# A change to a kernel

A Trainium2 kernel in raw Bass. Each change is traced through the code before it is run; then its result is given, and at the end why.

## The inputs

From the reference program:

~~~python
D_MODEL = 1024
BATCH = 1
SEQ = 256
DEPTH = 2
CHUNK = 64
PLE_DIM = 256
EPS = 1e-6
NEG_INF = -1e30
RET_HEADS = 4
RET_QK_DIM = 64
RET_V_DIM = 128
RET_ROPE_THETA = 10000.0
CA_HEADS = 8
CA_HEAD_DIM = 64
CA_BACK_CHUNKS = 8
CA_MAX_REL = 128
SW_Q_HEADS = 16
SW_KV_HEADS = 2
SW_HEAD_DIM = 64
SW_WINDOW = 128
SW_BACK_CHUNKS = SW_WINDOW // CHUNK - 1
ROPE_THETA = 500000.0
ROPE_DIM = SW_HEAD_DIM // 4
MOE_GROUPS = 4
MOE_EXPERTS_PER_GROUP = 4
MOE_TOP_K = 2
MOE_D_FF = 512
N_EVEN = (DEPTH + 1) // 2
N_ODD = DEPTH // 2
EVEN_IN_WIDTH = 2 * RET_HEADS * RET_QK_DIM + 2 * RET_HEADS * RET_V_DIM + 3 * CA_HEADS * CA_HEAD_DIM
EVEN_MIX_WIDTH = RET_HEADS * RET_V_DIM + CA_HEADS * CA_HEAD_DIM
ODD_IN_WIDTH = (SW_Q_HEADS + 2 * SW_KV_HEADS) * SW_HEAD_DIM
ODD_MIX_WIDTH = SW_Q_HEADS * SW_HEAD_DIM
kernel_name = "hybrid_streaming_retention_chunkattn_swa_hmoe"
~~~

The reference program's inputs, by name, type and shape:

~~~text
x: float32 [1, 256, 1024]
p: float32 [2, 1, 256, 256]
norm_mix: float32 [2, 1024]
norm_ffn: float32 [2, 1024]
norm_ple: float32 [2, 1024]
final_norm: float32 [1024]
even_w_in: float32 [1, 1024, 3072]
even_ret_gn: float32 [1, 512]
even_rel_bias: float32 [1, 8, 257]
even_w_out: float32 [1, 1024, 1024]
odd_w_qkv: float32 [1, 1024, 1280]
odd_b_qkv: float32 [1, 1280]
odd_sinks: float32 [1, 16]
odd_w_out: float32 [1, 1024, 1024]
odd_b_out: float32 [1, 1024]
moe_w_group: float32 [2, 1024, 4]
moe_b_group: float32 [2, 4]
moe_w_router: float32 [2, 1024, 4, 4]
moe_b_router: float32 [2, 4, 4]
moe_w_gate: float32 [2, 4, 4, 1024, 512]
moe_w_up: float32 [2, 4, 4, 1024, 512]
moe_w_down: float32 [2, 4, 4, 512, 1024]
ple_w_proj: float32 [2, 256, 1024]
ple_w_gate: float32 [2, 1024, 1024]
~~~

## The kernel

This version passes the check below. Parts that the changes do not touch are left out, as marked.

~~~python
from contextlib import ExitStack
import numpy as np
import concourse.bass as bass
from concourse import mybir
F32 = mybir.dt.float32
F32R = mybir.dt.float32r
I32 = mybir.dt.int32
ALU = mybir.AluOpType
ACT = mybir.ActivationFunctionType
AX = mybir.AxisListType
P = 128
D = 1024
KD = D // P
SEQ = 256
TT = SEQ // P
EPS = 1e-6
NEG = -1e30
CHUNK = 64
RH, RV = 4, 128
CH = 8
HD = 64
SH, SKV = 16, 2
# ... lines 23 to 26 left out
NE = G * E
FF = 512
KF = FF // P
PD = 256
BLK = 64
SLOTS = 2 * SEQ
LAST = SLOTS - BLK
MAXOV = 8
NSLOT = 9
UN = 4096
# ... lines 37 to 46 left out
def place_units():
    slot, before, landed, second = {}, {}, {}, {}
# ... lines 49 to 53 left out
        landed[n] = firsts[s]
# ... lines 55 to 61 left out
    for l, (u0, after, slots) in enumerate(((U_MOE0, U_HALVES0, BETWEEN_SLOTS), (U_MOE1, U_HALVES1, END_SLOTS))):
# ... lines 63 to 71 left out
def constants():
# ... lines 73 to 77 left out
    first = i < CHUNK
# ... lines 79 to 81 left out
        half = dim // 2
# ... lines 83 to 106 left out
def odd_group(n):
    t, j = divmod(n, 4)
    par, g = divmod(j, SKV)
    return t, g, [8 * g + par + 2 * i for i in range(4)]
OV_STEPS = {"products": ["gate_up", "turned", "y", "scattered"],
            "copies": ["rows", "tanh", "y_out"],
            "vectors": ["spread", "gates", "ag", "act", "first_onehots", "onehots", "hidden", "y_low"]}
# ... lines 114 to 119 stand in the diff
    wg_d = moe_w_gate.rearrange("l g e d f -> (l g e) d f")
    wu_d = moe_w_up.rearrange("l g e d f -> (l g e) d f")
    wd_d = moe_w_down.rearrange("l g e f d -> (l g e) f d")
    with ExitStack() as ctx:
        def sb(name, shape, dt=F32):
            return ctx.enter_context(nc.sbuf_tensor(name, shape, dt))
        named = {}
        def sem(name):
            if name not in named:
                named[name] = ctx.enter_context(nc.semaphore(name))
            return named[name]
        W = sb("weights", [P, NSLOT, UN])
# ... lines 132 to 137 left out
        BR = sb("router_bias", [P, 2, 20])
        SK = sb("sinks", [P, SH])
        ST = sb("norm_stats", [P, 7, 6])
        NSK = sb("minus_sinks", [P, SH])[:, :]
        HALF = sb("minus_half", [P, 8])
        RT = sb("router_temps", [P, 480])
        TBL = sb("block_table", [1, 17 + 2 * MAXOV], I32)
        with nc.sbuf_tensor("arena", [P, 7936], F32) as AR:
            pass
        with nc.sbuf_tensor("rows_split", [P, 2, TT, D], F32R) as HL:
            pass
# ... lines 149 to 155 stand in the diff
        WROW = sb("token_gates", [P, 2, SEQ])[:, :, :]
        PT2 = sb("scatter_onehots", [P, 2, SEQ], F32R)
# ... lines 158 to 164 stand in the diff
        ES = RT[:, 144:176].rearrange("p (t h) -> p t h", t=TT)
        B = [ctx.enter_context(nc.psum_tensor(f"bank{n}", [P, 512], F32)) for n in range(8)]
        XT = XB[:, TT * D:2 * TT * D].rearrange("p (k s) -> p k s", k=KD)
# ... lines 168 to 170 left out
        SCR = W[:, 6:8, :].rearrange("p n u -> p (n u)")
# ... lines 172 to 216 left out
        PINT = ar(3072, 3584).rearrange("p (k s) -> p k s", k=2)
        PIN = ar(3584, 4096).rearrange("p (t n) -> p t n", t=TT)
        THG = ar(0, 2048).rearrange("p (t n) -> p t n", t=TT)
# ... lines 220 to 223 left out
        def tok(t):
            return slice(t * P, (t + 1) * P)
        def quad(bank):
            return bank[:, :].rearrange("p (k s) -> p k s", k=4)
        def h_done(event, t):
            return 4 * event + 2 * t + 2
        def unit(n):
            return W[:, SLOT[n], :]
# ... lines 232 to 247 left out
        def landed(n):
            return sem(f"slot{SLOT[n]}_landed"), LANDED[n]
        def second_landed(n):
            return sem(f"slot{SLOT[n]}_second_landed"), SECOND[n]
        def ov_sem(l, name):
            return sem(f"ov{l}_{name}")
        def ov_wait(engine, l, b, step):
            name, value = ov_count(b, step)
            engine.wait_ge(ov_sem(l, name), value)
        block = ctx.enter_context(nc.Block())
        @block.sync
        def _(sp):
# ... lines 260 to 265 left out
            def put(n, dst, src):
                reusable(n)
                sp.dma_start(dst, src).then_inc(landed(n)[0], 16)
# ... lines 269 to 271 left out
            def rows(n, w, a):
                put(n, unit(n).rearrange("p (k n) -> p k n", k=KD), w[:, a:a + 512].rearrange("(k p) n -> p k n", p=P))
            def paired_rows(n, w, a):
                reusable(n)
                for g in range(SKV):
                    sp.dma_start(unit(n)[64 * g:64 * g + 64, :].rearrange("p (k n) -> p k n", k=KD),
                                 w[512 * g:512 * g + 512, a:a + 512].rearrange("(k p) n -> p k n", p=64))\
                        .then_inc(landed(n)[0], 16)
            def load(srcs, e, m, dst, done):
                s = srcs[m][e]
                if m < 2:
                    sp.dma_start(dst, s.rearrange("(p k) f -> p (k f)", p=P)).then_inc(done, 16)
                else:
                    sp.dma_start(dst.rearrange("p (j n) -> p j n", j=2), s.rearrange("(j p c) d -> p j (c d)", j=2, c=2))\
                        .then_inc(done, 16)
            def experts(l, u0):
                srcs = (wg_d, wu_d, wd_d)
                def load_half(e, m, n, half, done):
                    dst, s = unit(n)[:, half * 2048:(half + 1) * 2048], srcs[m][l * NE + e]
                    if m < 2:
                        src = s.rearrange("(p k) f -> p (k f)", p=P)[:, half * 2048:(half + 1) * 2048]
                    else:
                        src = s[256 * half:256 * half + 256, :].rearrange("(p c) d -> p (c d)", c=2)
                    sp.dma_start(dst, src).then_inc(done, 16)
                def half_reusable(n, half):
                    m = BEFORE[n]
                    before = [(l0, *divmod(m - u, 3)) for l0, u in ((0, U_MOE0), (1, U_MOE1))
                              if m is not None and u <= m < u + 3 * NE]
                    if not before:
                        if half == 0:
                            reusable(n)
                    else:
                        l0, e0, m0 = before[0]
                        done = ("y_halves", "y_ready") if m0 == 2 else ("gate_up_halves", "gate_up_ready")
                        sp.wait_ge(sem(done[half]), NE * l0 + e0 + 1)
                def load_down(e):
                    n = u0 + 3 * e + 2
# ... lines 309 to 321 stand in the diff
                with sp.If(novf > 0):
                    sp.wait_ge(sem("y_ready"), NE * (l + 1))
                    sp.wait_ge(sem("gate_up_ready"), NE * (l + 1))
                    sp.wait_ge(ov_sem(l, "used"), 1)
                    with sp.Fori(0, novf) as b:
                        e = sp.value_load(TBL[0:1, bass.ds(b + (17 + MAXOV), 1)], min_val=0, max_val=NE - 1)
                        sp.wait_ge(ov_sem(l, "used"), b + 1)
                        for m in range(3):
                            load(srcs, e + l * NE, m, W[:, m, :], ov_sem(l, "landed"))
                    sp.wait_ge(sem("moe_ready"), 2 * l + 2)
            sp.dma_start(H[:, 0, :], x[0, 0:P, :]).then_inc(sem("x0_landed"), 16)
            order = [0, 512, 1536, 2048, 2560, 1024]
            for half in range(2):
                sp.dma_start(unit(U_IN).rearrange("p (k n) -> p k n", k=KD)[:, 4 * half:4 * half + 4, :],
                             even_w_in[0][:, order[0]:order[0] + 512].rearrange("(p k) n -> p k n", p=P)
                             [:, 4 * half:4 * half + 4, :]).then_inc((landed(U_IN)[0], sem("first_unit_rest"))[half], 16)
            sp.dma_start(H[:, 1, :], x[0, P:SEQ, :]).then_inc(sem("x1_landed"), 16)
# ... lines 339 to 364 left out
            sp.dma_start(out[0, tok(0), :], OUTB[:, 0, :]).then_inc(sem("stored"), 16)
            sp.wait_ge(sem("out_ready"), 2)
            sp.dma_start(out[0, tok(1), 512:D], OUTB[:, 1, 512:D]).then_inc(sem("stored"), 16)
            sp.wait_ge(sem("out_by_act"), 1)
            sp.dma_start(out[0, tok(1), 0:512], OUTB[:, 1, 0:512]).then_inc(sem("stored"), 16)
            sp.wait_ge(sem("stored"), 48)
        @block.gpsimd
        def _(pool):
# ... lines 373 to 396 left out
            def experts(l):
# ... lines 398 to 407 left out
                pool.wait_ge(sem("moe_ready"), 2 * (l + 1))
# ... lines 409 to 430 left out
        def _(pe):
            def transposes(kn, t, banks):
                if kn == 0:
                    pe.wait_ge(sem(f"x{t}_landed"), 16)
                else:
                    pe.wait_ge(sem("h_updates"), h_done(kn - 1, t))
                for half in range(2):
                    for kk in range(4):
                        mm = pe.transpose(B[banks[half]][:, tok(kk)], H[:, t, 4 * half + kk:D:KD], ident)
                    mm.then_inc(sem("hT_ready"), 1)
# ... lines 441 to 454 left out
            def project_rows(n, t, bank, done, width=512, first=0):
                for half in range(2):
                    project_part(n, t, bank, half, done, width, first)
# ... lines 458 to 600 left out
            def experts(l, u0):
                kn, out, done = 3 * l + 1, (U_OUT0, U_OUT1)[l], f"out{l}_ready"
# ... lines 603 to 626 left out
                pe.matmul(B[2][:, 0:NE], one, M[:, 0, :], start=True, stop=False)
                pe.matmul(B[2][:, 0:NE], one, M[:, 1, :], start=False, stop=True).then_inc(sem("counts_ready"), 1)
                pe.matmul(B[1][:, 0:NE], low, M[:, 0, :], start=True, stop=True)
# ... lines 630 to 639 stand in the diff
                        if t == 1:
                            mm.then_inc(sem("rows_ready"), 1)
                def spread():
                    pe.wait_ge(sem("gates_ready"), l + 1)
                    pe.wait_ge(sem("rows_by_act"), 4 * (l + 1))
                    pe.wait_ge(sem("rows_by_dve"), 4 * (l + 1))
                    for c in range(4):
                        pe.matmul(B[6][:, tok(c)], RT[:, 404 + c:405 + c].to_broadcast([P, P]), ident, start=True, stop=True)
# ... lines 648 to 655 stand in the diff
                            a = k * FF + j * (FF // 2)
                            mm = pe.matmul(bank[j * BLK:(j + 1) * BLK, :].rearrange("p (m f) -> p m f", m=2), rows[:, k, :],
                                           W[:, slots, a:a + FF // 2], start=(k == 0), stop=(k == KD - 1))
                        if k == KD // 2 - 1 and halves is not None:
                            mm.then_inc(halves, 1)
                    return mm
                def turned_back():
# ... lines 663 to 680 stand in the diff
                                           start=start and part == 0, stop=stop and part == 1)
                    return mm
                def pair(n):
                    return slice(SLOT[n], SLOT[n + 1] + 1, SLOT[n + 1] - SLOT[n])
                def wait_unit(n):
                    s, w = landed(n)
                    pe.wait_ge(s, w)
                def wait_second(*ns):
                    for n in ns:
# ... lines 690 to 749 stand in the diff
                with pe.If(novf > 0):
                    pe.wait_ge(sem("ys_low_ready"), NE * (l + 1))
                    pe.drain().then_inc(ov_sem(l, "used"), 1)
                    with pe.Fori(0, novf) as b:
                        pe.wait_ge(ov_sem(l, "landed"), b * 48 + 48)
                        ov_wait(pe, l, b, "rows")
                        gate_up(B[4], XO, slice(0, 2), lambda: None, None).then_inc(ov_sem(l, "products"), 1)
                        ov_wait(pe, l, b, "act")
# ... lines 758 to 804 stand in the diff
                            mm = pe.matmul(B[bank][:, 0:256], XT[:, k, tok(1)], w[:, k, 256 * c:256 * c + 256],
                                           start=(k == 0), stop=(k == KD - 1))
                        mm.then_inc(sem("pg_ready"), 1)
# ... lines 808 to 858 left out
                pe.wait_ge(sem("mix1T_by_dve"), t + 1)
                pe.wait_ge(sem("mix1T_by_act"), t + 1)
            def project_kv(t):
# ... lines 862 to 867 stand in the diff
            project_rows(U_QKV + 1, 0, 5, "qkv_ready")
            xt_ready(3, 1)
            project_kv(1)
# ... lines 871 to 911 left out
        def _(act):
            def squares(kn, t):
                if kn == 0:
                    act.wait_ge(sem(f"x{t}_landed"), 16)
                else:
                    act.wait_ge(sem("h_updates"), h_done(kn - 1, t))
# ... lines 918 to 920 left out
            def xt_evac(kn, t, bank):
                act.wait_ge(sem("hT_ready"), 2 * (2 * kn + t) + 2)
                for kk in range(4):
                    i = act.activation(XT[:, 4 + kk, tok(t)], B[bank][:, tok(kk)], ACT.Copy, scale=NW[:, kn, 4 + kk:5 + kk])
                i.then_inc(sem("xT_by_act"), 1)
# ... lines 926 to 937 left out
            def in_evac(u):
# ... lines 939 to 942 left out
                act.activation(dst[u][:, 1, :], B[2 * (u % 2) + 1][:, :], ACT.Copy, scale=rstd(0, 1)).then_inc(sem("in_by_act"), 1)
# ... lines 944 to 959 left out
            def rg_tanh(t):
                act.wait_ge(sem("in_ready"), 10 + t + 1)
                act.wait_ge(sem("rstd_halved"), 1)
                act.activation(THR[:, t, :], B[2 + t][:, :], ACT.Tanh, scale=HR0[:, t:t + 1]).then_inc(sem("rg_tanh"), 1)
            def mix_evac0(t):
                act.wait_ge(sem("mix0_turned"), t + 1)
                copy(XT[:, 4:8, tok(t)], quad(B[2 * t])).then_inc(sem("mix0T_by_act"), 1)
# ... lines 967 to 993 left out
            def experts(l, u0):
                kn = 3 * l + 1
                for t in range(TT):
# ... lines 997 to 1000 left out
                    act.activation(HSP[0][:, t, :], H[:, t, :], ACT.Copy, scale=rstd(kn, t)).then_inc(sem("hs_high"), 1)
# ... lines 1002 to 1005 left out
                def rows(e, off=None, part=slice(0, KD), done="xe_ready"):
                    if off is None:
                        off = act.value_load(TBL[0:1, e:e + 1], min_val=0, max_val=LAST)
                    if NE * l + e >= 2:
                        act.wait_ge(sem("gate_up_ready"), NE * l + e - 1)
                    copy(XE[:, e % 2, part], XS[:, part, bass.ds(off, BLK)]).then_inc(sem(done), 1)
                def rows_evac(k):
# ... lines 1013 to 1030 stand in the diff
                def step(e):
                    v = NE * l + e
                    if e < NE:
# ... lines 1034 to 1040 stand in the diff
                        act.wait_ge(sem("y_ready"), v)
                        if e >= 3:
                            act.wait_ge(sem("sc_done"), (NE - 1) * l + e - 2)
                        copy(YS[:, (e - 1) % 2, :], B[7 if e < NE else 4][:, :]).then_inc(sem("ys_ready"), 1)
# ... lines 1045 to 1047 left out
                novf = act.value_load(TBL[0:1, 16:17], min_val=0, max_val=MAXOV - 1)
                with act.If(novf > 0):
                    act.wait_ge(sem("sc_done"), (NE - 1) * (l + 1))
                    with act.Fori(0, novf) as b:
                        off = act.value_load(TBL[0:1, bass.ds(b + 17, 1)], min_val=0, max_val=LAST)
                        act.wait_ge(ov_sem(l, "used"), b + 1)
                        copy(XO, XS[:, :, bass.ds(off, BLK)]).then_inc(ov_sem(l, "copies"), 1)
                        ov_wait(act, l, b, "gate_up")
                        act.activation(TH, B[4][:, 0:256], ACT.Tanh, scale=0.5).then_inc(ov_sem(l, "copies"), 1)
                        ov_wait(act, l, b, "y")
# ... lines 1058 to 1069 stand in the diff
            turned_rows(0, 1)
            gate_tanh(0, 0, 0)
# ... lines 1072 to 1078 stand in the diff
            def q_evac(t, bank):
                act.wait_ge(sem("q1_turned"), 2 * t + 2)
                copy(Q1T[:, 4:8, tok(t)], quad(B[bank])).then_inc(sem("q1T_by_act"), 1)
            def exps1(n):
# ... lines 1083 to 1086 left out
                for i, h in enumerate(heads):
                    act.activation(SC1[n % 2][:, tok(i)], B[4 + n % 2][:, tok(i)], ACT.Exp, bias=SM[:, t, h:h + 1],
                                   scale=HD ** -0.5, accum_out=SM[:, 2 + t, h:h + 1]).then_inc(sem("s1_exp"), 1)
# ... lines 1090 to 1097 left out
            def mix_evac(t):
                act.wait_ge(sem("pv1_ready"), 4 * t + 4)
                copy(XT[:, 1:KD:2, tok(t)], quad(B[1 + 6 * t])).then_inc(sem("mix1T_by_act"), 1)
# ... lines 1101 to 1120 left out
            experts(1, U_MOE1)
            turned_rows(1, 0)
            turned_rows(1, 1)
            gate_tanh(1, 0, 0)
# ... lines 1125 to 1131 stand in the diff
                act.wait_ge(sem("h_updates"), h_done(5, 1) + c)
                act.wait_ge(sem("squares_ready"), 13 + c)
                a, b = (0, 768) if c == 0 else (768, D)
# ... lines 1135 to 1138 left out
            act.activation(OUTB[:, 1, 0:512], OUTB[:, 1, 0:512], ACT.Copy, scale=rstd(6, 1)).then_inc(sem("out_by_act"), 1)
        @block.vector
        def _(dve):
            steps = [0]
            def then(ins):
                steps[0] += 1
                ins.then_inc(sem("dve_steps"), 1)
                dve.wait_ge(sem("dve_steps"), steps[0])
# ... lines 1147 to 1151 left out
            def xt_evac(kn, t, bank):
                dve.wait_ge(sem("hT_ready"), 2 * (2 * kn + t) + 1)
                dve.tensor_tensor(XT[:, 0:4, tok(t)], quad(B[bank]), NW[:, kn, 0:4].unsqueeze(2).to_broadcast([P, 4, P]),
                                  ALU.mult).then_inc(sem("xT_by_dve"), 1)
            def add_rows(t, half, bank):
                hh = H[:, t, half * 512:(half + 1) * 512]
                dve.tensor_tensor(hh, hh, B[bank][:, :], ALU.add).then_inc(sem("h_updates"), 1)
# ... lines 1159 to 1208 left out
            def turned(name, step, dst, evac):
                dve.wait_ge(sem(name), step)
                dve.tensor_copy(dst[:, 0:2, :].rearrange("p c s -> p (c s)"), B[4][:, :]).then_inc(sem(evac), 1)
# ... lines 1212 to 1237 left out
            for par in range(2):
                dve.wait_ge(sem("rs_ready"), par + 1)
# ... lines 1240 to 1284 left out
            def experts(l, u0):
                kn = 3 * l + 1
                def rows_low(t):
                    dve.wait_ge(sem("hs_high"), 2 * l + t + 1)
                    dve.scalar_tensor_tensor(out=HSP[1][:, t, :], in0=H[:, t, :], scalar=rstd(kn, t),
                                             in1=HSP[0][:, t, :].bitcast(F32), op0=ALU.mult, op1=ALU.subtract)\
                        .then_inc(sem("hs_low"), 1)
# ... lines 1292 to 1367 left out
                for t in range(TT):
                    then(dve.tensor_scalar(TMP[:, t, :], IOTA, S2[:, t, :], None, ALU.is_equal))
                    dve.scalar_tensor_tensor(out=PH[:, t, :], in0=IOTA, scalar=S1[:, t, :], in1=TMP[:, t, :],
                                             op0=ALU.is_equal, op1=ALU.add).then_inc(sem("onehots_ready"), 1)
                one = slice(0, 1)
                then(dve.tensor_scalar(OFW, OFF, float(LAST), None, ALU.min))
                dve.tensor_copy(TBL[0:1, 0:NE], OFW[one]).then_inc(sem("table_ready"), 1)
# ... lines 1375 to 1383 left out
                def row_slots(oc, start, first, end, valid, tmp):
                    then(dve.tensor_scalar(oc, start, C[:, C_PM:C_PM + 1], None, ALU.add))
                    dve.tensor_tensor(valid, oc, first, ALU.is_ge)
                    then(dve.tensor_tensor(tmp, oc, end, ALU.is_lt))
                    then(dve.tensor_tensor(valid, valid, tmp, ALU.mult))
# ... lines 1389 to 1396 stand in the diff
                    else:
                        ins.then_inc(done[0], 1)
                        dve.wait_ge(done[0], done[1])
                def slot_gates(par, col, spread=None, gates=None):
                    stepped(dve.scalar_tensor_tensor(out=SPREAD, in0=SROW.rearrange("p c s -> p (c s)"), scalar=col,
                                                     in1=WROW.rearrange("p c s -> p (c s)"), op0=ALU.is_equal, op1=ALU.mult),
                            spread)
                    stepped(dve.tensor_reduce(GATES[:, par:par + 1], SPREAD, AX.X, ALU.add), gates)
                def onehots(par, col, done, first=None):
                    stepped(dve.tensor_scalar(PTMP, SROW[:, 0, :], col, None, ALU.is_equal), first)
                    dve.scalar_tensor_tensor(out=PT2[:, par, :], in0=SROW[:, 1, :], scalar=col, in1=PTMP,
                                             op0=ALU.is_equal, op1=ALU.add).then_inc(done, 1)
                def hidden_rows(par, gu, done):
                    dve.scalar_tensor_tensor(out=US, in0=AG, scalar=GATES[:, par:par + 1], in1=gu[:, 256:512],
                                             op0=ALU.mult, op1=ALU.mult).then_inc(done, 1)
                def low_part(bank, par, done):
                    dve.tensor_tensor(PHT[:, par, :], bank[:, :], YS[:, par, :].bitcast(F32), ALU.subtract).then_inc(done, 1)
                for k in (1, 3, 5, 7):
                    dve.wait_ge(sem("rows_ready"), 8 * l + k + 1)
                    dve.tensor_scalar(XS[:, k, :], B[k][:, :], NW[:, kn, k:k + 1], None, ALU.mult).then_inc(sem("rows_by_dve"), 1)
                dve.wait_ge(sem("srow_copied"), l + 1)
                slot_gates(0, OC[:, 0:1])
                def step(e):
                    v = NE * l + e
                    if 2 <= e < NE:
                        dve.wait_ge(sem("ys_ready"), v - 1)
# ... lines 1423 to 1433 stand in the diff
                        dve.wait_ge(sem("ag_ready"), v + 1)
                        hidden_rows(e % 2, gu, sem("act_ready"))
                        if e >= 2:
                            dve.wait_ge(sem("sc_done"), (NE - 1) * l + e - 1)
                        onehots(e % 2, OC[:, e:e + 1], sem("pt2_ready"))
                    if e < NE - 1:
                        dve.wait_ge(sem("pt2_ready"), v + 1)
                        slot_gates((e + 1) % 2, OC[:, e + 1:e + 2])
                    if e in (3, 5):
                        k = (e - 3) // 2
                        dve.wait_ge(sem("pT_ready"), 2 * l + k + 1)
                        dve.tensor_copy(PINT[:, k, :], B[6][:, SEQ:2 * SEQ]).then_inc(sem("pT_copied"), 1)
# ... lines 1446 to 1472 left out
                dve.tensor_copy(TBL[0:1, 17 + MAXOV:17 + 2 * MAXOV], OVE[one]).then_inc(sem("table_ready"), 1)
# ... lines 1474 to 1476 left out
                for e in (NE - 2, NE - 1):
                    dve.wait_ge(sem("ys_ready"), NE * l + e + 1)
                    low_part(B[7 if e < NE - 1 else 4], e % 2, sem("ys_low_ready"))
                dve.wait_ge(sem("table_ready"), 2 * l + 2)
                novf = dve.value_load(TBL[0:1, 16:17], min_val=0, max_val=MAXOV - 1)
                with dve.If(novf > 0):
                    dve.wait_ge(sem("sc_done"), (NE - 1) * (l + 1))
                    with dve.Fori(0, novf) as b:
                        vector = lambda step: (ov_sem(l, "vectors"), ov_count(b, step)[1])
                        slot_gates(0, OC2[:, bass.ds(b, 1)], vector("spread"), vector("gates"))
                        ov_wait(dve, l, b, "tanh")
                        dve.scalar_tensor_tensor(out=AG, in0=TH, scalar=1.0, in1=B[4][:, 0:256], op0=ALU.add, op1=ALU.mult)\
                            .then_inc(ov_sem(l, "vectors"), 1)
                        ov_wait(dve, l, b, "ag")
# ... lines 1491 to 1497 stand in the diff
                for t in range(TT):
                    dve.wait_ge(sem("moe_ready"), 2 * l + t + 1)
                    for half in range(2):
                        add_rows(t, half, 2 * t + half)
            def update(l, t, half):
# ... lines 1503 to 1516 stand in the diff
            update(0, 0, 0)
# ... lines 1518 to 1524 stand in the diff
            def qkv_add(t, m):
                bank, width = ((4, 5, 0), (6, 7, 1))[t][m], (512, 512, 256)[m]
                dst = KV[:, t, :] if m == 2 else Q1[:, t, 512 * m:512 * m + 512]
# ... lines 1528 to 1530 left out
                return dve.scalar_tensor_tensor(out=dst, in0=B[bank][:, 0:width], scalar=rstd(3, t),
                                                in1=BQ[:, 512 * m:512 * m + width], op0=ALU.mult, op1=ALU.add)\
                    .then_inc(sem("qkv_added"), 1)
            def rotate(t, part):
                dve.wait_ge(sem("qkv_added"), 3 * t + part + 1)
# ... lines 1536 to 1550 left out
            def turned_q(t, bank):
                dve.wait_ge(sem("q1_turned"), 2 * t + 1)
                dve.tensor_copy(Q1T[:, 0:4, tok(t)], quad(B[bank])).then_inc(sem("q1T_by_dve"), 1)
            def turned_k(t, bank):
# ... lines 1555 to 1558 left out
                dve.tensor_copy(K1T[:, :, tok(t)], kt).then_inc(sem("k1T_copied"), 1)
# ... lines 1560 to 1584 left out
            def mix_evac(t):
                dve.wait_ge(sem("pv1_ready"), 4 * t + 2)
                dve.tensor_copy(XT[:, 0:KD:2, tok(t)], quad(B[6 * t])).then_inc(sem("mix1T_by_dve"), 1)
# ... lines 1588 to 1642 left out
                dve.wait_ge(sem("pg_tanh"), 8 + c)
# ... lines 1644 to 1646 left out
                                         op0=ALU.mult, op1=ALU.add).then_inc(sem("h_updates"), 1)
                if c == 0:
                    dve.wait_ge(sem("h_updates"), h_done(5, 1))
# ... lines 1650 to 1656 left out
            dve.wait_ge(sem("h_updates"), h_done(5, 1) + 1)
# ... lines 1658 to 1679 left out
~~~

## The check

Each version is built for the chip and then run in the instruction-level simulator with its race detector on. The run must end, and the outputs must be finite and agree with the reference within bounds. A version can fail by a data race, a semaphore race, a deadlock, NaN or inf, wrong values, a read of memory that it has not written, or a refusal by the build. The simulator fills memory that was never written with NaN and refuses most reads of bytes that still belong to an earlier tile.

## Change 1, to the kernel above

~~~diff
--- before.py
+++ after.py
@@ -114,6 +114,12 @@
 def ov_count(b, step):
     name = next(n for n in OV_STEPS if step in OV_STEPS[n])
     return name, b * len(OV_STEPS[name]) + (OV_STEPS[name].index(step) + 1)
+def gu_bank(e):
+    return e if e < 2 else 4 + e % 2
+def pp_bank(t, half):
+    return (6, 2)[t] + half
+def gate_bank(t, half):
+    return (4, 0)[t] + half
 def build(nc, x, p, norm_mix, norm_ffn, norm_ple, final_norm, even_w_in, even_ret_gn, even_rel_bias, even_w_out,
           odd_w_qkv, odd_b_qkv, odd_sinks, odd_w_out, odd_b_out, moe_w_group, moe_b_group, moe_w_router,
           moe_b_router, moe_w_gate, moe_w_up, moe_w_down, ple_w_proj, ple_w_gate, const, decay, flip, out, rel_rows):
@@ -149,7 +155,9 @@
         XE = sb("expert_rows", [P, 2, KD, BLK])
         YS = sb("expert_outputs", [P, 2, FF], F32R)
         GRIDS = sb("block_grids", [P, 4, 128])
-        XO = sb("overflow_rows", [P, KD, BLK])[:, :, :]
+        XO = XE[:, 0, :, :]
+        ACTO = sb("hidden_turned_odd", [P, KF, BLK])[:, :, :]
+        sb("hidden_turned_rest", [P, KF, BLK])
         sb("rows_split_rest", [P, 1024])
         PHT = sb("gather_onehots", [P, TT, SLOTS], F32R)
         SROW = sb("token_slots", [P, 2, SEQ])[:, :, :]
@@ -158,7 +166,7 @@
         SPREAD = sb("spread_gates", [P, 2 * SEQ])[:, :]
         PTMP = SPREAD[:, 0:SEQ]
         GATES = sb("slot_gates", [P, 2])
-        ACTT = sb("hidden_turned", [P, KF, BLK])[:, :, :]
+        ACTT = (sb("hidden_turned", [P, KF, BLK])[:, :, :], ACTO)
         TH, AG, US = (sb(name, [P, 256])[:, :] for name in ("gate_tanh", "gate_silu", "hidden"))
         LASTSQ, FIRSTSQ = RT[:, 0:1], RT[:, 1:2]
         SM = RT[:, 80:144].rearrange("p (n h) -> p n h", n=4)
@@ -309,13 +317,26 @@
                     for half in range(2):
                         half_reusable(n, half)
                         load_half(e, 2, n, half, (landed, second_landed)[half](n)[0])
+                def load_part(e, m, half):
+                    n = u0 + 3 * e + m
+                    half_reusable(n, half)
+                    load_half(e, m, n, half, (landed, second_landed)[half](n)[0])
                 for e in range(NE):
-                    n = u0 + 3 * e
-                    for half, m in ((0, 0), (1, 0), (0, 1), (1, 1)) if e == 3 else ((0, 0), (0, 1), (1, 0), (1, 1)):
-                        half_reusable(n + m, half)
-                        load_half(e, m, n + m, half, (landed, second_landed)[half](n + m)[0])
-                    if e >= 1:
-                        load_down(e - 1)
+                    if e == 3:
+                        load_part(3, 0, 0)
+                        load_part(3, 0, 1)
+                        for half in range(2):
+                            load_part(3, 1, half)
+                            load_part(2, 2, half)
+                            load_part(4, 0, half)
+                            load_part(4, 1, half)
+                        load_down(3)
+                    elif e != 4:
+                        for half in range(2):
+                            for m in range(2):
+                                load_part(e, m, half)
+                        if e >= 1:
+                            load_down(e - 1)
                 load_down(NE - 1)
                 sp.wait_ge(sem("table_ready"), 2 * l + 2)
                 novf = sp.value_load(TBL[0:1, 16:17], min_val=0, max_val=MAXOV - 1)
@@ -630,10 +651,11 @@
                 pe.matmul(B[1][:, NE:2 * NE], one, M[:, 0, :], start=True, stop=False)
                 pe.matmul(B[1][:, NE:2 * NE], low, M[:, 1, :], start=False, stop=True).then_inc(sem("ranks_ready"), 1)
                 unread(9)
-                for t in range(TT):
-                    pe.wait_ge(sem("onehots_ready"), 2 * l + t + 1)
-                    pe.wait_ge(sem("hs_low"), 2 * l + t + 1)
-                    for k in range(KD):
+                def gathered(group, t):
+                    if group == 0:
+                        pe.wait_ge(sem("onehots_ready"), 2 * l + t + 1)
+                        pe.wait_ge(sem("hs_low"), 2 * l + t + 1)
+                    for k in range(4 * group, 4 * group + 4):
                         for part in range(2):
                             mm = pe.matmul(B[k][:, :], HSP[part][:, t, k:D:KD], PH[:, t, :], start=(t + part == 0),
                                            stop=(t + part == TT))
@@ -648,8 +670,8 @@
                     for c in range(4):
                         mm = pe.matmul(B[7][:, tok(c)], RT[:, 86 + c:87 + c].to_broadcast([P, P]), ident, start=True, stop=True)
                     mm.then_inc(sem("srow_ready"), 1)
-                def gate_up(bank, rows, slots, second, halves):
-                    for k in range(KD):
+                def gate_up(bank, rows, slots, second, halves, parts=(0, 1)):
+                    for k in range(4 * parts[0], 4 * parts[-1] + 4):
                         if k == KD // 2:
                             second()
                         for j in range(2):
@@ -663,18 +685,20 @@
                     for c in range(2):
                         mm = pe.transpose(B[6][:, c * P:(c + 1) * P], US[:, c:2 * P:2], ident)
                     return mm
-                def down(bank, wd, second, halves):
+                def down(bank, hid, wd, second, halves):
                     for f in range(KF):
                         if f == KF // 2:
                             second()
                         for half in range(2):
-                            mm = pe.matmul(bank[half * BLK:(half + 1) * BLK, :], ACTT[:, 2 * (f % 2) + f // 2, :],
+                            mm = pe.matmul(bank[half * BLK:(half + 1) * BLK, :], hid[:, 2 * (f % 2) + f // 2, :],
                                            wd[:, f, half * 512:(half + 1) * 512], start=(f == 0), stop=(f == KF - 1))
                         if f == KF // 2 - 1 and halves is not None:
                             mm.then_inc(halves, 1)
                     return mm
-                def scatter(par, start, t, stop=False):
+                def scatter(par, start, t, stop=False, ready=None):
                     for part in range(2):
+                        if ready is not None:
+                            pe.wait_ge(sem(ready[part]), NE * (l + 1))
                         for half in range(2):
                             r = slice(half * BLK, (half + 1) * BLK)
                             mm = pe.matmul(B[2 * t + half][:, :], PT2[r, par, tok(t)], (YS, PHT)[part][r, par, :],
@@ -690,60 +714,81 @@
                         s, w = second_landed(n)
                         pe.wait_ge(s, w)
                 def second_half(e, n):
+                    if e == NE - 1:
+                        turned(e)
+                        scattered(e)
                     wait_second(n, n + 1)
-                    if e == 0:
-                        pe.wait_ge(sem("xe_ready"), NE * l + 1)
+                def turned(e):
+                    v = NE * l + e
+                    if e == 1:
+                        pe.wait_ge(sem("srow_copied"), l + 1)
+                    pe.wait_ge(sem("act_ready"), v)
+                    if v >= 2:
+                        pe.wait_ge(sem("actt_ready"), v - 1)
+                    if e in (4, 6):
+                        pe.wait_ge(sem("pT_copied"), 2 * l + e // 2 - 1)
+                    turned_back().then_inc(sem("act_turned"), 1)
+                def scattered(e):
+                    pe.wait_ge(sem("pt2_ready"), NE * l + e - 1)
+                    pe.wait_ge(sem("ys_low_ready"), NE * l + e - 1)
+                    scatter(e % 2, e == 2, 0)
+                    scatter(e % 2, e == 2, 1).then_inc(sem("sc_done"), 1)
                 def step(e):
                     def v(after=0):
                         return NE * l + e + after
-                    if e == 1:
-                        spread()
-                    if e < NE:
-                        if e == 0:
-                            pe.wait_ge(sem("xe_first"), l + 1)
-                            pe.wait_ge(sem("rows_by_act"), 4 * l + 3)
-                        else:
-                            pe.wait_ge(sem("xe_ready"), v(1))
-                        if v() >= 2:
-                            pe.wait_ge(sem("act_ready"), v(-1))
+                    if 2 <= e < NE:
+                        pe.wait_ge(sem("xe_ready"), v(1))
+                        pe.wait_ge(sem("act_ready"), v(-1))
                         n = u0 + 3 * e
                         wait_unit(n)
                         wait_unit(n + 1)
-                        gate_up(B[4 + e % 2], XE[:, e % 2], pair(n), lambda: second_half(e, n), sem("gate_up_halves"))\
+                        gate_up(B[gu_bank(e)], XE[:, e % 2], pair(n), lambda: second_half(e, n), sem("gate_up_halves"))\
                             .then_inc(sem("gate_up_ready"), 1)
+                    if 1 <= e < NE - 1:
+                        turned(e)
+                    if 2 <= e < NE - 1:
+                        scattered(e)
                     if e >= 1:
-                        if e == 1:
-                            pe.wait_ge(sem("srow_copied"), l + 1)
-                        pe.wait_ge(sem("act_ready"), v())
-                        if v() >= 2:
-                            pe.wait_ge(sem("actt_ready"), v(-1))
-                        if e in (4, 6):
-                            pe.wait_ge(sem("pT_copied"), 2 * l + e // 2 - 1)
-                        turned_back().then_inc(sem("act_turned"), 1)
-                    def scattered():
-                        pe.wait_ge(sem("pt2_ready"), v(-1))
-                        pe.wait_ge(sem("ys_low_ready"), v(-1))
-                        scatter(e % 2, e == 2, 0)
-                        scatter(e % 2, e == 2, 1).then_inc(sem("sc_done"), 1)
-                    if 2 <= e < NE:
-                        scattered()
-                    if e >= 1:
-                        wait_unit(u0 + 3 * (e - 1) + 2)
+                        n = u0 + 3 * (e - 1) + 2
+                        wait_unit(n)
                         pe.wait_ge(sem("actt_ready"), v())
                         if v() >= 2 and e < NE:
                             pe.wait_ge(sem("ys_low_ready"), v(-1))
-                        n = u0 + 3 * (e - 1) + 2
-                        down(B[7 if e < NE else 4], unit(n).rearrange("p (k d) -> p k d", k=KF), lambda: wait_second(n), sem("y_halves"))\
-                            .then_inc(sem("y_ready"), 1)
+                        def second():
+                            if e == NE - 1:
+                                turned(NE)
+                            wait_second(n)
+                        down(B[7 if e < NE else 4], ACTT[(e - 1) % 2], unit(n).rearrange("p (k d) -> p k d", k=KF), second,
+                             sem("y_halves")).then_inc(sem("y_ready"), 1)
                     if e == NE:
-                        scattered()
+                        scattered(e)
                     if e in (3, 5):
                         k = (e - 3) // 2
                         pe.wait_ge(sem("p_landed"), 16 * (l + 1))
                         for t in range(TT):
                             mm = pe.transpose(B[6][:, SEQ + t * P:SEQ + (t + 1) * P], PIN[:, t, k * P:(k + 1) * P], ident)
                         mm.then_inc(sem("pT_ready"), 1)
-                for e in range(NE + 1):
+                def first_rows(e):
+                    n = u0 + 3 * e
+                    pe.wait_ge(sem("xe_first"), 2 * l + e + 1)
+                    wait_unit(n)
+                    wait_unit(n + 1)
+                    gate_up(B[gu_bank(e)], XE[:, e], pair(n), None, sem("gate_up_halves"), (0,))
+                def other_rows(e):
+                    n = u0 + 3 * e
+                    pe.wait_ge(sem("xe_ready"), NE * l + e + 1)
+                    gate_up(B[gu_bank(e)], XE[:, e], pair(n), lambda: wait_second(n, n + 1), None, (1,))\
+                        .then_inc(sem("gate_up_ready"), 1)
+                gathered(0, 0)
+                gathered(0, 1)
+                gathered(1, 0)
+                first_rows(0)
+                gathered(1, 1)
+                first_rows(1)
+                spread()
+                other_rows(0)
+                other_rows(1)
+                for e in range(1, NE + 1):
                     step(e)
                 pe.wait_ge(sem("table_ready"), 2 * l + 2)
                 novf = pe.value_load(TBL[0:1, 16:17], min_val=0, max_val=MAXOV - 1)
@@ -758,47 +803,47 @@
                         pe.matmul(B[7][:, :], PT2[:, 1, 0:P], YS[:, 1, :], start=True, stop=True)
                         turned_back().then_inc(ov_sem(l, "products"), 1)
                         ov_wait(pe, l, b, "hidden")
-                        down(B[7], W[:, 2, :].rearrange("p (k d) -> p k d", k=KF), lambda: None, None).then_inc(ov_sem(l, "products"), 1)
+                        down(B[7], ACTT[0], W[:, 2, :].rearrange("p (k d) -> p k d", k=KF), lambda: None, None).then_inc(ov_sem(l, "products"), 1)
                         ov_wait(pe, l, b, "y_low")
                         ov_wait(pe, l, b, "onehots")
                         scatter(0, False, 0)
                         scatter(0, False, 1).then_inc(ov_sem(l, "products"), 1)
                         pe.drain().then_inc(ov_sem(l, "used"), 1)
                 pe.wait_ge(sem("pt2_ready"), NE * (l + 1))
-                pe.wait_ge(sem("ys_low_ready"), NE * (l + 1))
                 for t in range(TT):
-                    scatter(1, False, t, stop=True).then_inc(sem("moe_ready"), 1)
+                    scatter(1, False, t, stop=True, ready=("ys_ready", "ys_low_ready")).then_inc(sem("moe_ready"), 1)
             def ple(l, gate, halves):
                 kn = 3 * l + 2
                 def p_product(t):
-                    pe.wait_ge(sem("h_updates"), h_done(kn - 1, t))
+                    if t == 1:
+                        pe.wait_ge(sem("h_updates"), h_done(kn - 1, t))
                     pe.wait_ge(sem("pT_copied"), 2 * l + 2)
                     s, v = landed(halves)
                     pe.wait_ge(s, v)
                     wp = unit(halves)[:, 0:2 * D].rearrange("p (k n) -> p k n", k=2)
                     for half in range(2):
                         for k in range(2):
-                            mm = pe.matmul(B[2 * t + half][:, :], PINT[:, k, tok(t)], wp[:, k, half * 512:(half + 1) * 512],
+                            mm = pe.matmul(B[pp_bank(t, half)][:, :], PINT[:, k, tok(t)], wp[:, k, half * 512:(half + 1) * 512],
                                            start=(k == 0), stop=(k == 1))
                     mm.then_inc(sem("pp_ready"), 1)
-                transposes(kn, 0, (4, 5))
                 p_product(0)
-                transposes(kn, 1, (6, 7))
+                transposes(kn, 0, (gate_bank(0, 0), gate_bank(0, 1)))
+                transposes(kn, 1, (gate_bank(1, 0), gate_bank(1, 1)))
                 xt_ready(kn, 0)
-                project_rows(gate, 0, 4, "pg_ready")
-                project_rows(gate + 1, 0, 5, "pg_ready")
+                project_rows(gate, 0, gate_bank(0, 0), "pg_ready")
+                project_rows(gate + 1, 0, gate_bank(0, 1), "pg_ready")
                 p_product(1)
                 xt_ready(kn, 1)
-                project_rows(gate, 1, 6, "pg_ready")
+                project_rows(gate, 1, gate_bank(1, 0), "pg_ready")
                 if l == 0:
-                    transposes(3, 0, (0, 1))
+                    transposes(3, 0, (pp_bank(0, 0), pp_bank(0, 1)))
                 if l == 0:
-                    project_rows(gate + 1, 1, 7, "pg_ready")
+                    project_rows(gate + 1, 1, gate_bank(1, 1), "pg_ready")
                 else:
                     s, v = landed(gate + 1)
                     pe.wait_ge(s, v)
                     w = unit(gate + 1).rearrange("p (k n) -> p k n", k=KD)
-                    for c, bank in enumerate((7, 5)):
+                    for c, bank in enumerate((gate_bank(1, 1), 5)):
                         if c == 1:
                             pe.wait_ge(sem("pg_tanh"), 6)
                         for k in range(KD):
@@ -862,6 +907,7 @@
                 pe.wait_ge(sem("qkv_rest_landed"), 16)
                 project_rows(U_HALVES0, t, t, "qkv_ready", width=256, first=2 * D)
             xt_ready(3, 0)
+            pe.wait_ge(sem("pg_tanh"), 3)
             project_kv(0)
             project_rows(U_QKV, 0, 4, "qkv_ready")
             transposes(3, 1, (2, 3))
@@ -1013,18 +1059,14 @@
                     act.wait_ge(sem("rows_ready"), 8 * l + k + 1)
                     act.activation(XS[:, k, :], B[k][:, :], ACT.Copy, scale=NW[:, kn, k:k + 1]).then_inc(sem("rows_by_act"), 1)
                 act.wait_ge(sem("table_ready"), 2 * l + 1)
-                first = act.value_load(TBL[0:1, 0:1], min_val=0, max_val=LAST)
-                rows_evac(0)
-                rows_evac(2)
-                rows_evac(4)
-                act.wait_ge(sem("rows_by_act"), 4 * l + 2)
-                act.wait_ge(sem("rows_by_dve"), 4 * l + 2)
-                rows(0, first, slice(0, 4), "xe_first")
-                rows_evac(6)
-                act.wait_ge(sem("rows_by_act"), 4 * (l + 1))
-                act.wait_ge(sem("rows_by_dve"), 4 * (l + 1))
-                rows(0, first, slice(4, KD))
-                rows(1)
+                offs = [act.value_load(TBL[0:1, e:e + 1], min_val=0, max_val=LAST) for e in range(2)]
+                for half in range(2):
+                    rows_evac(4 * half)
+                    rows_evac(4 * half + 2)
+                    act.wait_ge(sem("rows_by_act"), 4 * l + 2 * half + 2)
+                    act.wait_ge(sem("rows_by_dve"), 4 * l + 2 * half + 2)
+                    for e in range(2):
+                        rows(e, offs[e], slice(4 * half, 4 * half + 4), ("xe_first", "xe_ready")[half])
                 act.wait_ge(sem("srow_ready"), l + 1)
                 copy(SROW.rearrange("p c s -> p (c s)"), B[6][:, :])
                 act.activation(WROW.rearrange("p c s -> p (c s)"), B[7][:, :], ACT.Copy, scale=0.5).then_inc(sem("srow_copied"), 1)
@@ -1034,7 +1076,7 @@
                         act.wait_ge(sem("gate_up_ready"), v + 1)
                         if v >= 1:
                             act.wait_ge(sem("ag_ready"), v)
-                        act.activation(TH, B[4 + e % 2][:, 0:256], ACT.Tanh, scale=0.5).then_inc(sem("th_ready"), 1)
+                        act.activation(TH, B[gu_bank(e)][:, 0:256], ACT.Tanh, scale=0.5).then_inc(sem("th_ready"), 1)
                     if e < NE - 2:
                         rows(e + 2)
                     if 1 <= e <= NE:
@@ -1058,12 +1100,12 @@
                         copy(YS[:, 0, :], B[7][:, :]).then_inc(ov_sem(l, "copies"), 1)
             def turned_rows(l, t):
                 kn = 3 * l + 2
-                xt_evac(kn, t, 5 + 2 * t)
+                xt_evac(kn, t, gate_bank(t, 1))
                 squares(kn, t)
             def gate_tanh(l, t, half):
                 act.wait_ge(sem("rstd_ready"), 2 * (3 * l + 2) + t + 1)
                 act.wait_ge(sem("pg_ready"), 4 * l + 2 * t + half + 1)
-                act.activation(THG[:, t, half * 512:(half + 1) * 512], B[4 + 2 * t + half][:, :], ACT.Tanh,
+                act.activation(THG[:, t, half * 512:(half + 1) * 512], B[gate_bank(t, half)][:, :], ACT.Tanh,
                                scale=rstd(3 * l + 2, t)).then_inc(sem("pg_tanh"), 1)
             experts(0, U_MOE0)
             turned_rows(0, 0)
@@ -1072,7 +1114,7 @@
             gate_tanh(0, 0, 1)
             squares(3, 0)
             gate_tanh(0, 1, 0)
-            xt_evac(3, 0, 1)
+            xt_evac(3, 0, pp_bank(0, 1))
             gate_tanh(0, 1, 1)
             squares(3, 1)
             xt_evac(3, 1, 3)
@@ -1125,7 +1167,7 @@
             gate_tanh(1, 0, 1)
             squares(6, 0)
             gate_tanh(1, 1, 0)
-            for c, bank in enumerate((7, 5)):
+            for c, bank in enumerate((gate_bank(1, 1), 5)):
                 act.wait_ge(sem("pg_ready"), 8 + c)
                 act.activation(THG[:, 1, 512 + 256 * c:768 + 256 * c], B[bank][:, 0:256], ACT.Tanh, scale=rstd(5, 1))\
                     .then_inc(sem("pg_tanh"), 1)
@@ -1389,8 +1431,8 @@
                     then(dve.scalar_tensor_tensor(out=oc, in0=oc, scalar=1.0, in1=valid, op0=ALU.add, op1=ALU.mult))
                     then(dve.tensor_scalar(oc, oc, 1.0, None, ALU.subtract))
                 row_slots(OC, OFW, OFF, CI, MK, MK2)
-                def hidden_turned(done):
-                    dve.tensor_copy(ACTT.rearrange("p f s -> p (f s)"), B[6][:, 0:KF * BLK]).then_inc(done, 1)
+                def hidden_turned(par, done):
+                    dve.tensor_copy(ACTT[par].rearrange("p f s -> p (f s)"), B[6][:, 0:KF * BLK]).then_inc(done, 1)
                 def stepped(ins, done):
                     if done is None:
                         then(ins)
@@ -1423,11 +1465,11 @@
                         low_part(B[7], e % 2, sem("ys_low_ready"))
                     if 1 <= e <= NE:
                         dve.wait_ge(sem("act_turned"), v)
-                        if v >= 2:
-                            dve.wait_ge(sem("y_ready"), v - 1)
-                        hidden_turned(sem("actt_ready"))
+                        if v >= 3:
+                            dve.wait_ge(sem("y_ready"), v - 2)
+                        hidden_turned((e - 1) % 2, sem("actt_ready"))
                     if e < NE:
-                        gu = B[4 + e % 2]
+                        gu = B[gu_bank(e)]
                         dve.wait_ge(sem("th_ready"), v + 1)
                         dve.scalar_tensor_tensor(out=AG, in0=TH, scalar=1.0, in1=gu[:, 0:256], op0=ALU.add, op1=ALU.mult)\
                             .then_inc(sem("ag_ready"), 1)
@@ -1491,7 +1533,7 @@
                         hidden_rows(0, B[4], ov_sem(l, "vectors"))
                         onehots(0, OC2[:, bass.ds(b, 1)], ov_sem(l, "vectors"), vector("first_onehots"))
                         ov_wait(dve, l, b, "turned")
-                        hidden_turned(ov_sem(l, "vectors"))
+                        hidden_turned(0, ov_sem(l, "vectors"))
                         ov_wait(dve, l, b, "onehots")
                         ov_wait(dve, l, b, "y_out")
                         low_part(B[7], 0, ov_sem(l, "vectors"))
@@ -1503,14 +1545,14 @@
                 c = slice(half * 512, (half + 1) * 512)
                 dve.wait_ge(sem("pp_ready"), 2 * l + t + 1)
                 dve.wait_ge(sem("pg_tanh"), 4 * l + 2 * t + half + 1)
-                then(dve.scalar_tensor_tensor(out=THG[:, t, c], in0=THG[:, t, c], scalar=1.0, in1=B[2 * t + half][:, :],
+                then(dve.scalar_tensor_tensor(out=THG[:, t, c], in0=THG[:, t, c], scalar=1.0, in1=B[pp_bank(t, half)][:, :],
                                               op0=ALU.add, op1=ALU.mult))
                 dve.scalar_tensor_tensor(out=H[:, t, c], in0=THG[:, t, c], scalar=0.5, in1=H[:, t, c],
                                          op0=ALU.mult, op1=ALU.add).then_inc(sem("h_updates"), 1)
             def turned_rows(l):
                 kn = 3 * l + 2
                 for t in range(TT):
-                    xt_evac(kn, t, 4 + 2 * t)
+                    xt_evac(kn, t, gate_bank(t, 0))
                     mean_square(kn, t)
             experts(0, U_MOE0)
             turned_rows(0)
@@ -1518,7 +1560,7 @@
             update(0, 0, 1)
             mean_square(3, 0)
             update(0, 1, 0)
-            xt_evac(3, 0, 0)
+            xt_evac(3, 0, pp_bank(0, 0))
             update(0, 1, 1)
             mean_square(3, 1)
             xt_evac(3, 1, 2)
~~~

### Trace

1. Hunks in the diff's order.
 - Helpers: `gu_bank` (B0, B1, then B4/B5), `pp_bank` (6,7 / 2,3), `gate_bank` (4,5 / 0,1).
 - SBUF: `XO` becomes `XE[:, 0]`; `ACTO` and a 256-float remainder take XO's 512 floats; `ACTT` becomes a pair.
 - SP: loads of experts 2 to 4 are reordered (`landed`, `second_landed`).
 - PE gather: `gathered(group, t)`, with k split into 0..3 and 4..7; touches HSP, PH, B0..B7, `rows_ready`.
 - `gate_up` takes `parts`, `down` takes `hid`, `scatter` takes `ready`.
 - PE steps: `turned` and `scattered` move; `first_rows` and `other_rows` are new.
 - Overflow, final scatter and PLE banks change; a `pg_tanh` wait of 3 is added.
 - ACT: XE is filled in halves for experts 0 and 1 (`xe_first`, `xe_ready`).
 - DVE: `hidden_turned(par)`, a `y_ready` wait of v-2, new banks.

2. XO on XE[:, 0]. ACT copies into XO after `used >= b+1`. The first `used` follows `pe.drain()`, which comes after all gate_up products. For b>0, `used` follows the previous trip's drain. Layer 1's `rows(0)` runs on the same ACT queue after it waited for the overflow's "gate_up". Closed.

3. ACTT pair. DVE step e writes `ACTT[(e-1)%2]`, last read by the down of step e-2, whose increment brings `y_ready` to v-2. For e=3, l=0 that is 1; for e=1, l=1 v=17 and the wait is 15, the step-15 down that read ACTT[0]. The v-2 wait covers it. B6 is still guarded by `actt_ready` v-1 inside `turned`.

4. SP order. Sequence: (3,0) both halves, then per half (3,1), (2,2), (4,0), (4,1), then `load_down(3)`; e=4 is skipped and e=5 issues `load_down(4)`. Every unit is loaded once. SLOT and BEFORE lie in the left-out `place_units`, so a cycle over slots cannot be shown from these lines. Each half still waits for the consumption count of its own predecessor.

5. Does the split gate_up count right? `first_rows` runs k=0..3 and increments `gate_up_halves` at k=3; `other_rows` runs k=4..7, calls `second` at k=4 and increments `gate_up_ready`. start is at k=0 and stop at k=7, and bank B[e] is not started again between. Writing B0 needs B0 evacuated: `xe_first` comes after `rows_by_act` and `rows_by_dve` reach 4l+2. At e=2 the scatter starts on B0/B1, after `turned(2)` waited `act_ready` for expert 1, so both readers of B1 are done. Closed.

6. End of the PE steps. At e=15 `turned(15)` needs act_ready 15 (expert 14) and `scattered(15)` needs ys_low 14, produced at the top of DVE step 15; neither needs the unfinished gate_up(15). `turned(16)`, inside the down of step 15, needs hidden 15, which follows gate_up_ready 16, already issued. sc_done gets 15 per layer from e=2..16. No cycle.

7. PLE banks. `p_product(0)` now writes B6/B7 early: where no overflow trip runs, the last B7 reader is covered by the `ys_low_ready` wait in the final scatter, and B6 by `actt_ready` and `pT_copied`; an overflow trip's readers are covered by PE's waits for "y_low" and "hidden". `transposes(kn, 1, (0, 1))` waits h_done(kn-1, 1), past the adds from B0/B1. `transposes(3, 0, (6, 7))` waits h_done(2, 0), past the updates from B6/B7. `project_kv(0)` on B0 has `pg_tanh` 3, the tanh of (1,0). `project_kv(1)` on B1 follows transposes(3,1), which waits h_done(2,1), behind the fourth tanh. Closed.

8. XE against the gather. What memory is XE? `rows_split` [P, 2, TT, D] is opened and closed with `pass`, 4096 floats per partition. The tensors opened right after it are XE 1024, YS 1024, GRIDS 512, the XO place 512 and `rows_split_rest` 1024: exactly 4096. The diff pads ACTO's 256 floats with 256 more, keeping that sum. So these overlay HL, and XE is its first 1024 floats: one part of HL for t=0. The HSP definition is left out, but the high and low parts indexed `HSP[part][:, t, ...]` fit HL's shape [2, TT, D], and HL is reserved under the name rows_split.

9. Old order: t outer, all k inner. `rows_ready` rises only at t=1, so when `xe_first` data was written, every t=0 read of HSP was already complete. TensorE products complete in program order by the Trainium skill's page "TensorE: Matmul & The Clock Gate". The old code wrote only expert 0's first four rows of XE at that point, and the rest after all eight evacuations.

10. New order: `gathered(0, 0)`, `gathered(0, 1)`, `gathered(1, 0)`, then `first_rows(0)`. The second call brings `rows_ready` to 8l+4. ACT and DVE evacuate k=0..3, and ACT, with `rows_by_act` and `rows_by_dve` at 4l+2, runs `rows(0, ...)` and `rows(1, ...)` into XE[:, 0, 0:4] and XE[:, 1, 0:4], floats 0..255 and 512..767 of that t=0 row.

11. Meanwhile `gathered(1, 0)` reads `HSP[part][:, 0, k:D:KD]` for k=4..7: stride 8 over all 1024 floats, so it hits both ranges. Does anything order it before the ACT copies? `gathered(1, 0)` increments nothing, since `then_inc` is under `if t == 1`. ACT's waits before the copies are `table_ready`, `rows_ready` up to 8l+3 itself, `rows_by_act` and `rows_by_dve` at 4l+2 (the last needing 8l+4), and for layer 1 `gate_up_ready` of the previous layer. None is later than `gathered(0, 1)`. The Trainium skill's page "Trainium Architecture — The Big Picture" says engines run in parallel and order only through semaphores. The PE read and the ACT write are unordered.

12. Could the overlay sit elsewhere? If XE covered a t=1 row, the old code would already have conflicted with k=4..7 at t=1; the old timing is consistent only with t=0. The high or low part makes no difference, as both are read in `gathered(1, 0)`.

13. Forecast: the loads, ACTT pair, step order and PLE banks close as far as printed. The split gather leaves t=0 source rows being read while ACT overwrites them through XE, on every schedule unordered. The race detector should report it in the first expert layer, before any wrong value reaches an output. The remaining doubt is the unseen HSP line.

Verdict before the run: it fails with a data race (chance of passing: 13 in 100).

### Result

The version failed with a data race.

~~~text
RaceCondition: Single-core race (core 0)
WRITE(expert_rows) without proper synchronization with prior op READ(rows_split) which is PE instruction #347, but this WRITE is only synchronized with PE instructions through #346.
Prior Instruction I-1088 :  PE Matmult out=[dt.float32@bank4_set:[[512, 128], [1, 512]]] in=[dt.float32r@gather_onehots_set:[[1024, 128], [1, 512]], dt.float32r@rows_split_set+4:[[4096, 128], [8, 128]]] start_tensor_calc=True stop_tensor_calc=False tile_size=(128, 128) tile_position=(0, 0) 
Current Instruction I-3548 : ACT Activation out=[dt.float32@expert_rows_set:[[1024, 128], [1, 256]]] in=[dt.float32@normalised_set:R[Activation_tmp_3546][[4096, 128], [512, 4], [1, 64]], 0, 1, 0] func=ActivationFunctionType.Copy  update:S[xe_first]++1
~~~

## Trying a fix

Step 11 of the trace already found this fault. PE #347 is the bank4 product of `gathered(1, 0)`, reading `rows_split` at +4 with step 8; the `xe_first` copy into `expert_rows` covers PE only through #346, the end of `gathered(0, 1)`. All t=0 reads must precede the first `rows_ready`.

~~~diff
--- before.py
+++ after.py
@@ -781,6 +781,6 @@
                         .then_inc(sem("gate_up_ready"), 1)
                 gathered(0, 0)
+                gathered(1, 0)
                 gathered(0, 1)
-                gathered(1, 0)
                 first_rows(0)
                 gathered(1, 1)
~~~

Every t=0 read now precedes the first `rows_ready` increment, and ACT copies only after four of them, so the XE writes are ordered. Bank starts, counts and the `onehots_ready` and `hs_low` waits keep their order: `gathered(0, 0)` still comes first, and t=1 reads lie outside XE. No space changes. The risk is a second fault hidden behind this one, most likely in the reordered loads, whose slots depend on left-out lines. Chance of passing: 79 in 100.

The patched version passed the check.

The run confirms that the `expert_rows` race is gone and that no second fault shows in the simulator; the patched version was not run on a chip. The swap cures the fault. "must precede the first `rows_ready`" asks too much: preceding the fourth, 8l+4, is enough. It gives up `gathered(1, 0)` beside the evacuation of k=0..3. Another place is a semaphore on that call's last product, awaited by ACT before the copies.

## Why change 1 failed

The rule comes from the code and the message: no buffer overlaid on `rows_split` may be written until the gather reads of those bytes are ordered before the write.

In the kernel before the change t was the outer loop, so every t=0 product preceded the first `rows_ready`, and the waits for evacuated results also covered the t=0 source rows.

The skill's architecture page calls unsynchronised access to one memory a real hazard. A chip could gather overwritten rows; not run.

The trace in hindsight. The forecast was right, and for the cause reported. Steps 8 to 11 decided it, and they hold. Step 10's ranges recount to 0..255 and 512..767; the message shows the first, 256 floats. Step 12 gives one range too wide: in the old ACT order `rows_evac(4)`, which waits for `rows_ready` 8l+5, came before the first copy into `XE`, so k=4 was already ordered and only k=5..7 at t=1 could have conflicted; its conclusion stands. Step 8 rested on the left-out HSP definition, which the message settles: the gather reads `rows_split` with row 4096 and step 8. Step 4 left the slot order open because `place_units` is not printed; the patched version keeps the same load order, so no deadlock came from it in the simulator. Its last sentence is too wide: where a unit's predecessor in the slot is not an expert's unit, `half_reusable` waits only for half 0, and half 1 is covered by following it on SP. The trace named no second fault.

To carry over. When a producing loop is reordered so that its consumers start earlier, list the buffers laid over the loop's source and check that each write there waits for the last read of those bytes, not only for the results it copies.
